# A change to a kernel

A Trainium2 kernel in raw Bass. Each change is traced through the code before it is run; then its result is given, and at the end why.

## The inputs

From the reference program:

~~~python
D_MODEL = 1024
BATCH = 1
SEQ = 256
DEPTH = 1
CHUNK = 64
Q_BLOCK = 128
ATT_HEADS = 8
ATT_HEAD_DIM = 64
ATT_WIDTH = ATT_HEADS * ATT_HEAD_DIM
IDX_HEADS = 8
IDX_DIM = 64
TOPK_MAX = 256
REL_BUCKETS = 32
REL_MAX_DIST = 1024
CONV_CH = 512
CONV_WIDTH = 31
N_BRANCH = 2
PEER_HEADS = 8
N_KEYS = 128
N_EXPERTS = N_KEYS * N_KEYS
PEER_QDIM = 256
PEER_HALF = PEER_QDIM // 2
PEER_TOPK = 16
PEER_TOKEN_BLOCK = 128
PLE_DIM = 256
EPS = 1e-6
IN_WIDTHS = (ATT_WIDTH, ATT_WIDTH, ATT_WIDTH, IDX_HEADS * IDX_DIM, IDX_DIM, IDX_HEADS, 2 * CONV_CH, N_BRANCH * D_MODEL)
IN_TOTAL = 3 * ATT_WIDTH + IDX_HEADS * IDX_DIM + IDX_DIM + IDX_HEADS + 2 * CONV_CH + N_BRANCH * D_MODEL
CTX_LEN = 256
GRID_W = 64
D_MIX = D_MODEL
D_CONV = D_MIX // 2
D_RWKV = D_MIX - D_CONV
RWKV_HEAD = 64
RWKV_HEADS = D_RWKV // RWKV_HEAD
W_LORA = 64
A_LORA = 64
G_LORA = 128
N_DIR = 2
D_FF = ((8 * D_MODEL // 3 + 127) // 128) * 128
PROJ = 3 * D_CONV + 3 * D_RWKV + W_LORA + A_LORA + G_LORA
def setup_inputs(seed=0):
    out = dict(first_inputs(seed))
    for name, value in second_inputs(seed + 1).items():
        if name != "x":
            out[name + "_2"] = value
    return out
def setup_inputs(seed=0):
    import zlib
    import numpy as np
    out = dict(_drawn_inputs(seed))
    spreads = {}
    factors = {'rel_bias': 3.026,
     'b_gate': 5.868,
     'q_norm_g': 3.935,
     'k_norm_g': 4.287,
     'conv_ln_b': 3.869,
     'ple_norm_g': 6.212,
     'ctx_2': 8.0,
     'c_ctx_2': 8.0,
     'ada_b_2': 4.541,
     'rw_w0_2': 3.631,
     'rw_w_up_2': 8.0,
     'rw_a0_2': 2.868,
     'rw_k_k_2': 24.172,
     'rw_k_a_2': 8.0,
     'rw_ln_g_2': 5.931,
     'rw_ln_b_2': 64.0,
     'ffn_conv_b_2': 40.77,
     'norm2_g_2': 3.113}
    for name, (base, spread) in spreads.items():
        noise = np.random.default_rng([zlib.crc32(name.encode()), seed]).standard_normal(out[name].shape)
        drawn = base * np.exp(spread * noise) if base else spread * noise
        out[name] = __import__('jax').numpy.asarray(drawn.astype(out[name].dtype))
    for name, factor in factors.items():
        out[name] = (out[name] * factor).astype(out[name].dtype)
    return out
~~~

## The kernel

This version passes the check below. Parts that the changes do not touch are left out, as marked.

~~~python
from contextlib import ExitStack
import math
import numpy as np
import concourse.bass as bass
from concourse import mybir
F32 = mybir.dt.float32
U32 = mybir.dt.uint32
ALU = mybir.AluOpType
ACT = mybir.ActivationFunctionType
AX_X = mybir.AxisListType.X
P = 128
T = 256
TB = T // P
D = 1024
DC = D // P
# ... lines 16 to 23 left out
PH, NK, PK = 8, 128, 16
NSEL = PH * PK
QUARTERS = 4
HEADS = PH // QUARTERS
NCAND = sum(PK // (a + 1) for a in range(PK))
# ... lines 29 to 41 left out
RING = 9
GROUP = 3
# ... lines 44 to 52 left out
    at, out = 0, {}
# ... lines 54 to 60 left out
    at, out = 0, {}
# ... lines 62 to 69 left out
        at, w = cols[name]
# ... lines 71 to 106 left out
    def part(w, k0, kc, c0, n, at=0):
# ... lines 108 to 144 left out
def build(nc, dram, out_dram):
# ... lines 146 to 149 left out
    with ExitStack() as ctx:
        sems = {}
        def S(name):
            if name not in sems:
                sems[name] = ctx.enter_context(nc.semaphore(name))
            return sems[name]
        def whole(handle, shape):
            return handle[tuple(slice(0, n) for n in shape)]
        def sb(name, shape, dt=F32):
            return whole(ctx.enter_context(nc.sbuf_tensor(name, shape, dt)), shape)
        class Steps:
            def __init__(self, eng, name):
                self.eng, self.sem, self.n = eng, S(name), 0
            def run(self, ins):
                ins.then_inc(self.sem, 1)
                self.n += 1
            def settle(self, behind=0):
                if self.n > behind:
                    self.eng.wait_ge(self.sem, self.n - behind)
            def link(self, ins):
                self.run(ins)
                self.settle()
# ... lines 172 to 175 left out
        actT = sb("actT", [P, DC, T])
# ... lines 177 to 182 left out
        def K(name, p=P):
            at, n = KC[name]
            return const[0:p, at:at + n]
# ... lines 186 to 189 left out
        AUX = whole(ctx.enter_context(nc.psum_tensor("aux", [P, 4, 512], F32)), [P, 4, 512])
# ... lines 191 to 236 left out
        eidx = r.take(TB * NSEL, U32).rearrange("p (b n) -> p b n", b=TB)
# ... lines 238 to 249 left out
        qpT = chunks(16)
        rest = r
        r = Region(ARENA - 3072)
        keysT = r.take(2 * PH * NK).rearrange("p (g n) -> p g n", g=2 * PH)
        gbc = r.take(D)
        r = rest
        sc = [r.take(2 * PH * NK).rearrange("p (g n) -> p g n", g=2 * PH) for _ in range(TB)]
# ... lines 257 to 262 left out
        ci = r.take(HEADS * NCAND).rearrange("p (g n) -> p g n", g=HEADS)
        tsc = r.take(HEADS * PK).rearrange("p (g n) -> p g n", g=HEADS)
        tpos = r.take(HEADS * PK, U32).rearrange("p (g n) -> p g n", g=HEADS)
        tposf = r.take(HEADS * PK).rearrange("p (g n) -> p g n", g=HEADS)
        eq = r.take(PK * NCAND).rearrange("p (g n) -> p g n", g=PK)
        eif = r.take(HEADS * PK)
# ... lines 269 to 331 left out
        r.at = hold
# ... lines 333 to 354 left out
        def bc(ap, *shape):
            while len(ap.shape) < len(shape):
                ap = ap.unsqueeze(len(ap.shape))
            return ap.to_broadcast(list(shape))
        n_parts = [0, 0]
        landed_at = []
        for i, (_, _, parts) in enumerate(tiles):
# ... lines 362 to 379 left out
        def pe_tile(pe, name, buffer=True):
            i = tile_at[name]
            _, width, parts = tiles[i]
            pe.wait_ge(S(f"landed{i % WSLOTS}"), landed_at[i])
            if buffer and i >= 2:
                pe.wait_ge(S(f"freed{i % 2}"), i // 2)
            kc = parts[0][1]
            return ring[:, i % WSLOTS, 0:kc * width].rearrange("p (k n) -> p k n", n=width), G[i % 2]
        def pe_features(pe, name, act, n_chunks=4):
            w, out = pe_tile(pe, name)
            kc = w.shape[1]
            for c in range(n_chunks):
                for k in range(kc):
                    mm = nc.tensor.matmul(out[:, c * T:(c + 1) * T], w[:, k, c * P:(c + 1) * P], act[:, k, :],
                                          start=(k == 0), stop=(k == kc - 1))
            mm.then_inc(S("tile_done"), 1)
# ... lines 396 to 403 left out
        def product(eng, name, chunks=4):
            i = tile_at[name]
            eng.wait_ge(S("tile_done"), i + 1)
            return G[i % 2]
        def freed(name):
            return S(f"freed{tile_at[name] % 2}")
        def feat(ps, n=4):
            return ps[:, 0:n * T].rearrange("p (c t) -> p c t", c=n)
# ... lines 412 to 423 left out
        def act_norm(act, tag, src, dst, col, ready=(), gain=False):
# ... lines 425 to 431 left out
            nc.scalar.activation(stat[:, col + 2:col + 4], stat[:, col:col + 2], ACT.Sqrt, scale=1.0 / D,
                                 bias=K("eps")).then_inc(S("norm_root"), 1)
# ... lines 434 to 437 left out
        def dve_norm(dve, steps, tag, src, dst, col, gain=None, ready=()):
# ... lines 439 to 446 left out
            for b in range(TB) if gain is not None else (1,):
# ... lines 448 to 450 left out
                else:
                    ins = nc.vector.scalar_tensor_tensor(dst[:, b, :], src[:, b, :], r_, gain, ALU.mult, ALU.mult)
# ... lines 453 to 491 left out
        def pe_project(pe):
            pe.wait_ge(S("const_in"), 16)
            pe.wait_ge(S("rel_in"), 32)
            nc.tensor.matmul(AUX[0:AH, 0, 0:3 * P], relb, onehot, start=True, stop=True).then_inc(S("rel_pe"), 1)
# ... lines 496 to 586 left out
        def act_first(act):
# ... lines 588 to 591 left out
            nc.scalar.copy(hbias, AUX[0:AH, 0, 0:3 * P]).then_inc(S("rel_cp"), 1)
# ... lines 593 to 596 left out
            nc.scalar.activation(sg, feat(product(act, "glu_g")), ACT.Sigmoid).then_inc(freed("glu_g"), 1)
            for g, name in enumerate(("q", "k")):
                nc.scalar.copy(qk[:, 2 * g:2 * g + 2, :], toks(product(act, name))).then_inc(freed(name), 1)
            act.wait_ge(freed("k"), tile_at["k"] // 2 + 1)
            act.wait_ge(freed("q"), tile_at["q"] // 2 + 1)
            nc.scalar.activation(qksq, qk, ACT.Square).then_inc(S("qk_sq"), 1)
            nc.scalar.copy(vtok, toks(product(act, "v"))).then_inc(freed("v"), 1)
            act.wait_ge(S("toep_pe"), 1)
            nc.scalar.copy(toep, AUX[:, :, :].rearrange("p i (h t) -> p (i h) t", h=2)).then_inc(S("toep_cp"), 1)
            act.wait_ge(S("qk_ss"), 1)
            nc.scalar.activation(qks, qks, ACT.Sqrt, scale=1.0 / HD, bias=K("eps")).then_inc(S("qk_rt"), 1)
            nc.scalar.copy(qiT, feat(product(act, "qi"))).then_inc(freed("qi"), 1)
            out = product(act, "kiwi")
            nc.scalar.copy(kiT, out[:, 0:T])
            nc.scalar.copy(wi, out[:, 512:512 + TB * AH].rearrange("p (b n) -> p b n", b=TB)).then_inc(freed("kiwi"), 1)
            act.wait_ge(freed("kiwi"), tile_at["kiwi"] // 2 + 1)
            act.wait_ge(freed("qi"), tile_at["qi"] // 2 + 1)
            act.sem_inc(S("qi_cp"), 2)
# ... lines 615 to 623 left out
            def gates_of(i):
# ... lines 625 to 628 left out
                ins.then_inc(freed(f"gate{i}"), 1)
# ... lines 630 to 632 left out
            nc.scalar.activation(lnr, AUX[:, 1, 0:T], ACT.Sqrt, bias=K("eps")).then_inc(S("cv_rt"), 1)
# ... lines 634 to 637 left out
            for b in range(TB):
# ... lines 639 to 644 left out
                nc.scalar.copy(prT[:, 0:m, :], AUX[:, 0:m // 4, :].rearrange("p i (h t) -> p (i h) t", t=P)).then_inc(
                    S("pt_cp"), 1)
                act.wait_ge(S("av_pe"), b + 1)
                nc.scalar.copy(attT[:, :, b * P:(b + 1) * P],
                               AUX[:, 0, :].rearrange("p (c t) -> p c t", c=4)).then_inc(S("av_cp"), 1)
        def dve_first(dve, st):
# ... lines 651 to 661 left out
            dve.wait_ge(freed("glu_g"), tile_at["glu_g"] // 2 + 1)
            nc.vector.tensor_tensor(upad[:, :, TAPS - 1:], ps, sg, ALU.mult).then_inc(freed("glu_a"), 1)
            dve.wait_ge(freed("glu_a"), tile_at["glu_a"] // 2 + 1)
# ... lines 665 to 675 left out
            dve.sem_inc(S("conv_y"), 1)
# ... lines 677 to 683 left out
            nc.vector.tensor_tensor(qk4, qk4, bc(qks, P, 4 * AH, HD), ALU.mult).then_inc(S("qk_n"), 1)
# ... lines 685 to 687 left out
            for b in range(TB):
# ... lines 689 to 691 left out
                st.link(nc.vector.tensor_scalar(score[:, 0:n], logit[:, 0, 0:n], wi[:, b, HEAD[0]:HEAD[0] + 1], None,
                                                ALU.mult))
                for s_ in range(1, AH):
                    w = wi[:, b, HEAD[s_]:HEAD[s_] + 1]
                    ins = nc.vector.scalar_tensor_tensor(score[:, 0:n], logit[:, s_, 0:n], w, score[:, 0:n],
                                                         ALU.mult, ALU.add)
                    if s_ < AH - 1:
                        st.link(ins)
                ins.then_inc(S("ix_score"), 1)
                dve.wait_ge(S("ix_score"), b + 1)
                hide = K("hide").rearrange("p (b t) -> p b t", b=TB)[:, b, 0:n]
                st.link(nc.vector.scalar_tensor_tensor(score[:, 0:n], score[:, 0:n], IDX_SCALE, hide,
                                                       ALU.mult, ALU.add))
                for i in range(TOPK // 8):
                    src = score[:, 0:n] if i == 0 else work[:, b, 0:n]
                    st.link(nc.vector.max(out=top8, in_=src))
                    st.link(nc.vector.match_replace(out=work[:, b, 0:n], in_to_replace=top8, in_values=src,
                                                    imm_value=TAKEN))
                st.link(nc.vector.tensor_scalar(work[:, b, 0:n], work[:, b, 0:n], TAKEN / 3, HIDE,
                                                ALU.is_gt, ALU.mult))
            dve.wait_ge(S("cv_mean"), 1)
            st.link(nc.vector.tensor_tensor(ycv, ycv, AUX[:, 0:1, 0:T].to_broadcast([P, CC, T]), ALU.subtract))
# ... lines 714 to 716 left out
            st.link(nc.vector.reciprocal(lnr, lnr))
            nc.vector.tensor_tensor(ycv, ycv, lnr.unsqueeze(1).to_broadcast([P, CC, T]), ALU.mult).then_inc(S("cv_n"), 1)
            for b in range(TB):
# ... lines 720 to 725 left out
                st.link(nc.vector.tensor_tensor(bias8[:, :, 0:n], toep[:, :, off:off + n],
                                                work[:, b, 0:n].unsqueeze(1).to_broadcast([P, AH, n]), ALU.add))
                dve.wait_ge(S("lg_pe"), b + 1)
                st.link(nc.vector.scalar_tensor_tensor(logit[:, :, 0:n], aux_slots(n), HD ** -0.5, bias8[:, :, 0:n],
                                                       ALU.mult, ALU.add))
                st.link(nc.vector.tensor_reduce(smax, logit[:, :, 0:n], AX_X, ALU.max))
                nc.vector.tensor_tensor(logit[:, :, 0:n], logit[:, :, 0:n], bc(smax, P, AH, n),
                                        ALU.subtract).then_inc(S("lg_sub"), 1)
                dve.wait_ge(S("lg_exp"), b + 1)
                st.link(nc.vector.tensor_reduce(ssum, logit[:, :, 0:n], AX_X, ALU.add))
                st.link(nc.vector.reciprocal(ssum, ssum))
                nc.vector.tensor_tensor(logit[:, :, 0:n], logit[:, :, 0:n], bc(ssum, P, AH, n),
# ... lines 738 to 740 left out
            for i in range(2):
                if i:
                    some(3)
                dve.wait_ge(freed("gate2"), tile_at["gate2"] // 2 + 1)
                dve.wait_ge(freed("gate3"), tile_at["gate3"] // 2 + 1)
                nc.vector.tensor_tensor(mixT[:, 4 * i:4 * i + 4, :], feat(product(dve, f"conv_out{i}")),
                                        gates[:, DC + 4 * i:DC + 4 * i + 4, :], ALU.mult).then_inc(
                                            freed(f"conv_out{i}"), 1)
            for i in range(2):
                some(3)
                nc.vector.tensor_tensor(ysq, feat(product(dve, f"att_out{i}")), gates[:, 4 * i:4 * i + 4, :],
                                        ALU.mult).then_inc(freed(f"att_out{i}"), 1)
                dve.wait_ge(freed(f"att_out{i}"), tile_at[f"att_out{i}"] // 2 + 1)
# ... lines 754 to 759 left out
        def add_product(dve, name, tag, between=None):
            for i in range(2):
# ... lines 762 to 764 left out
                nc.vector.tensor_tensor(dst, toks(product(dve, f"{name}{i}")), dst, ALU.add).then_inc(
                    freed(f"{name}{i}"), 1)
        def wait_freed(eng, name):
            eng.wait_ge(freed(name), tile_at[name] // 2 + 1)
# ... lines 769 to 773 left out
        def pool_first(pool):
# ... lines 775 to 781 left out
            pool.dma_start(keysT, dram["keysT"]).then_inc(S("keys_in"), 16)
# ... lines 783 to 808 left out
        PER_TURN = RING // GROUP
        TURNS, REST = divmod(NSEL, RING)
        GROUPS = PER_TURN * TURNS + 1
        SUMS = AUX[:, 0:2, :]
        assert 0 < REST <= GROUP
        ON_PE = 2
        assert GROUP == ON_PE + 1 and REST == ON_PE
        def pe_summed(b, t, g):
            return t * (PER_TURN * ON_PE) + (GROUPS * b + g) * ON_PE
        def dve_added(b, t, g):
            return t * PER_TURN + ((GROUPS - 1) * b + g)
        def turn_slots(b, t, first=0, count=RING):
            for k in range(first, first + count):
                n = NSEL * b + k
                yield k, n % RING, t * RING + n, t + n // RING + 1
        SELECT_PIECES = 5
        SELECT_TURNS = 20
        def score_bank(quarter, b):
            return 2 * (quarter % 2) + b
        def pe_queries(pe):
            pe_turn(pe, "n2", normed, aux)
            turned(pe, "n2")
            pe.wait_ge(S("keys_in"), 16)
            for i in range(QUARTERS + 1):
                if i < QUARTERS:
                    pe_features(pe, f"peer_q{i}", actT)
                if i:
                    wait_freed(pe, f"peer_q{i - 1}")
                    for b in range(TB):
                        if i > 2:
                            pe.wait_ge(S("sc_cp"), TB * (i - 3) + b + 1)
                        for g in range(4 * i - 4, 4 * i):
                            mm = nc.tensor.matmul(AUX[:, score_bank(i - 1, b), (g % 4) * P:(g % 4 + 1) * P],
                                                  qpT[:, g, b * P:(b + 1) * P], keysT[:, g, :], start=True, stop=True)
                        mm.then_inc(S("sc_pe"), 1)
        def act_queries(act):
            wait_freed(act, "mix_out0")
            act_norm(act, "n2", xres, normed, 8, ready=[("dve_mixed", 1), ("ada_used", 6 * DC)], gain=True)
            copy_turned(act, "n2", aux, None, None, actT, 0)
            for i in range(QUARTERS + 1):
                if i < QUARTERS:
                    nc.scalar.copy(qpT[:, 4 * i:4 * i + 4, :], feat(product(act, f"peer_q{i}"))).then_inc(
                        freed(f"peer_q{i}"), 1)
                if i:
                    for b in range(TB):
                        act.wait_ge(S("sc_pe"), TB * (i - 1) + b + 1)
                        nc.scalar.copy(sc[b][:, 4 * i - 4:4 * i, :],
                                       AUX[:, score_bank(i - 1, b), :].rearrange("p (g n) -> p g n", n=P)).then_inc(
                            S("sc_cp"), 1)
        def act_select(act, b, quarter):
            for _ in range(SELECT_PIECES - 1):
                yield
            act.wait_ge(S("gate_sub"), QUARTERS * b + quarter + 1)
            nc.scalar.activation(tsc, tsc, ACT.Exp).then_inc(S("gate_exp"), 1)
            yield
        def dve_queries(dve, st):
            wait_freed(dve, "mix_out0")
            wait_freed(dve, "mix_out1")
            dve.sem_inc(S("dve_mixed"), 1)
            dve.wait_ge(S("gbc_in"), 16)
            dve_norm(dve, st, "n2", xres, normed, 8, gain=gbc)
            copy_turned_plain(dve, "n2")
            for part, n in ((slice(0, 2 * DC), 2), (slice(2 * DC, 6 * DC), 1)):
                dst = modT[:, part, 0:n]
                bias = C("ada_b", part.start, part.stop - part.start)
                st.run(nc.vector.tensor_tensor(dst, dst, bc(bias, P, part.stop - part.start, n), ALU.add))
            st.settle()
            for g, first, n, gain in NORMS.values():
                ins = nc.vector.scalar_tensor_tensor(scaleT[:, g, :], modT[:, first + DC:first + 2 * DC, n], 1.0,
# ... lines 878 to 881 left out
        def copy_turned_plain(dve, tag):
            for i in (1, 3):
                dve.wait_ge(S("turn_pe"), so_far(tag, DC // 2, i + 1))
                nc.vector.tensor_copy(actT[:, 2 * i:2 * i + 2, :],
                                      aux[i].rearrange("p (c t) -> p c t", c=2)).then_inc(S("turn_dve"), 1)
        def dve_select(dve, st, b, quarter):
            heads = range(quarter * PH // QUARTERS, (quarter + 1) * PH // QUARTERS)
            n_h = len(heads)
            n_s = 2 * n_h
            scores = sc[b][:, 2 * heads[0]:2 * heads[-1] + 2, :]
            turn = QUARTERS * b + quarter
            dve.wait_ge(S("sc_cp"), TB * quarter + b + 1)
            for g in range(n_s):
                st.run(nc.vector.max(out=sv[:, g, 0:8], in_=scores[:, g, :]))
            st.settle()
            for g in range(n_s):
                st.run(nc.vector.max_index(out=si[:, g, 0:8], in_max=sv[:, g, 0:8], in_values=scores[:, g, :]))
                st.run(nc.vector.match_replace(out=sc2[:, g, :], in_to_replace=sv[:, g, 0:8],
                                               in_values=scores[:, g, :], imm_value=TAKEN))
            st.settle()
            yield
            for g in range(n_s):
                st.run(nc.vector.max(out=sv[:, g, 8:16], in_=sc2[:, g, :]))
            st.settle()
            for g in range(n_s):
                st.run(nc.vector.max_index(out=si[:, g, 8:16], in_max=sv[:, g, 8:16], in_values=sc2[:, g, :]))
            st.settle()
            yield
            st.link(nc.vector.tensor_copy(sif, si))
            v = sv.rearrange("p (h s) k -> p h s k", s=2)
            ix = sif.rearrange("p (h s) k -> p h s k", s=2)
            at = 0
            for a in range(PK // 2):
                n = PK // (a + 1)
                st.run(nc.vector.tensor_tensor(cs[:, :, at:at + n], v[:, :, 0, a:a + 1].to_broadcast([P, n_h, n]),
                                               v[:, :, 1, 0:n], ALU.add))
                st.run(nc.vector.scalar_tensor_tensor(ci[:, :, at:at + n],
                                                      ix[:, :, 0, a:a + 1].to_broadcast([P, n_h, n]), float(NK),
                                                      ix[:, :, 1, 0:n], ALU.mult, ALU.add))
                at += n
            n = PK // 2
            st.run(nc.vector.tensor_tensor(cs[:, :, at:at + n], v[:, :, 0, n:PK],
                                           v[:, :, 1, 0:1].to_broadcast([P, n_h, n]), ALU.add))
            st.run(nc.vector.scalar_tensor_tensor(ci[:, :, at:at + n], ix[:, :, 0, n:PK], float(NK),
                                                  ix[:, :, 1, 0:1].to_broadcast([P, n_h, n]), ALU.mult, ALU.add))
            st.settle()
            yield
            for h in range(n_h):
                st.run(nc.vector.max(out=tsc[:, h, 0:8], in_=cs[:, h, :]))
            st.settle()
            for h in range(n_h):
                st.run(nc.vector.max_index(out=tpos[:, h, 0:8], in_max=tsc[:, h, 0:8], in_values=cs[:, h, :]))
                st.run(nc.vector.match_replace(out=cs2[:, h, :], in_to_replace=tsc[:, h, 0:8], in_values=cs[:, h, :],
                                               imm_value=TAKEN))
            st.settle()
            for h in range(n_h):
                st.run(nc.vector.max(out=tsc[:, h, 8:16], in_=cs2[:, h, :]))
            st.settle()
            for h in range(n_h):
                st.run(nc.vector.max_index(out=tpos[:, h, 8:16], in_max=tsc[:, h, 8:16], in_values=cs2[:, h, :]))
            st.settle()
            st.link(nc.vector.tensor_copy(tposf, tpos))
            yield
            for h in range(n_h):
                st.link(nc.vector.tensor_tensor(eq, K("iota").unsqueeze(1).to_broadcast([P, PK, NCAND]),
                                                bc(tposf[:, h, :], P, PK, NCAND), ALU.is_equal))
                st.link(nc.vector.tensor_tensor(eq, eq, ci[:, h:h + 1, :].to_broadcast([P, PK, NCAND]), ALU.mult))
                st.link(nc.vector.tensor_reduce(eif[:, h * PK:(h + 1) * PK], eq, AX_X, ALU.add))
            es = slice(heads[0] * PK, (heads[-1] + 1) * PK)
            nc.vector.tensor_copy(eidx[:, b, es], eif).then_inc(S("eidx_ok"), 1)
            st.link(nc.vector.tensor_copy(gsum, tsc[:, :, 0]))
            nc.vector.tensor_tensor(tsc, tsc, bc(gsum, P, n_h, PK), ALU.subtract).then_inc(
                S("gate_sub"), 1)
            dve.wait_ge(S("gate_exp"), turn + 1)
            st.link(nc.vector.tensor_reduce(gsum, tsc, AX_X, ALU.add))
            st.link(nc.vector.reciprocal(gsum, gsum))
            nc.vector.tensor_tensor(gate[:, b, es].rearrange("p (h k) -> p h k", h=n_h), tsc,
                                    bc(gsum, P, n_h, PK), ALU.mult).then_inc(S("gates_done"), 1)
            dve.wait_ge(S("gates_done"), turn + 1)
            yield
        def pool_rows(pool):
            for n in range(TB * NSEL):
                b, i = divmod(n, NSEL)
                if i % (NSEL // QUARTERS) == 0:
                    pool.wait_ge(S("eidx_ok"), QUARTERS * b + i // (NSEL // QUARTERS) + 1)
                if n >= RING:
                    former = divmod(n - RING, NSEL)
                    t, k = divmod(former[1], RING)
                    g, j = divmod(k, GROUP)
                    if j == ON_PE:
                        pool.wait_ge(S("row_added"), dve_added(former[0], t, g) + 1)
                    else:
                        pool.wait_ge(S("row_used"), pe_summed(former[0], t, g) + j + 1)
                nc.gpsimd.indirect_dma_start(
                    out=rows[:, n % RING, :], out_offset=None, in_=dram["experts"],
                    in_offset=bass.IndirectOffsetOnAxis(ap=eidx[:, b, i:i + 1], axis=0),
                ).then_inc(S(f"row{n % RING}"), 16)
        def dve_group(dve, b, t, g, count):
            for k, pos, n, filled in turn_slots(b, t, g * GROUP, count):
                dve.wait_ge(S(f"row{pos}"), filled * 16)
                j = k - g * GROUP
# ... lines 983 to 986 left out
            nc.vector.tensor_tensor(acts[:, g, 0:count], gelu[:, g, 0:count],
                                    gate[:, b, bass.ds(t * RING + g * GROUP, count)], ALU.mult).then_inc(S("acts_ok"), 1)
            if count == GROUP:
# ... lines 990 to 993 left out
                nc.vector.scalar_tensor_tensor(xres[:, b, :], rows[:, pos, D:2 * D], acts[:, g, ON_PE:GROUP],
                                               xres[:, b, :], ALU.mult, ALU.add).then_inc(S("row_added"), 1)
        def act_group(act, b, t, g, count):
# ... lines 997 to 999 left out
            for k, pos, n, filled in turn_slots(b, t, g * GROUP, count):
                j = k - g * GROUP
                if j < ON_PE:
                    nc.scalar.activation(diag[:, pos, :], K("ident"), ACT.Copy,
                                         scale=acts[:, g, j:j + 1]).then_inc(S("diag_ok"), 1)
        def pe_group(pe, b, t, g, count):
            for k, pos, n, filled in turn_slots(b, t, g * GROUP, count):
                j = k - g * GROUP
# ... lines 1008 to 1016 left out
        def groups_of_rows(eng, group, b, first, last):
            while first < last:
                t, g = divmod(first, PER_TURN)
# ... lines 1020 to 1022 left out
                elif g or t == 0 or last - first < 2 * PER_TURN:
                    group(eng, b, t, g, GROUP)
                    first += 1
                else:
                    end = min(last // PER_TURN, TURNS)
                    with eng.Fori(t, end) as i:
                        for g in range(PER_TURN):
                            group(eng, b, i, g, GROUP)
                    first = PER_TURN * end
        def pe_rows(pe, b, first, last):
            if first == 0:
                if b:
                    pe.wait_ge(S("sums_read"), b)
                else:
                    pe.wait_ge(S("sc_cp"), 4 * TB)
# ... lines 1038 to 1043 left out
        def act_ple(act):
            act_norm(act, "n3", xres, normed, 16, ready=[("sums_read", TB)])
            copy_turned(act, "n3", aux, lambda c: C("ple_g", c), None, actT, 0)
            for i in range(2):
                nc.scalar.activation(sgate[:, :, 512 * i:512 * (i + 1)], toks(product(act, f"ple_gate{i}")),
                                     ACT.Sigmoid).then_inc(freed(f"ple_gate{i}"), 1)
        def dve_ple(dve, st):
            dve_norm(dve, st, "n3", xres, normed, 16, ready=[("sums_read", TB)])
            copy_turned(dve, "n3", aux, lambda c: C("ple_g", c), None, actT, 1)
            for i in range(2):
                cols = slice(512 * i, 512 * (i + 1))
                wait_freed(dve, f"ple_gate{i}")
                st.link(nc.vector.tensor_tensor(sgate[:, :, cols], pproj[:, :, cols], sgate[:, :, cols], ALU.mult))
                nc.vector.tensor_tensor(xres[:, :, cols], xres[:, :, cols], sgate[:, :, cols],
                                        ALU.add).then_inc(S("ple_ok"), 1)
        def pe_ple(pe):
            pe_turn(pe, "n3", normed, aux, ready=[("sums_read", TB)])
            turned(pe, "n3")
            for i in range(2):
                pe_tokens(pe, f"ple_gate{i}", actT)
        def act_ple_proj(act):
# ... lines 1065 to 1067 left out
            for i in range(2):
                nc.scalar.copy(pproj[:, :, 512 * i:512 * (i + 1)], toks(product(act, f"ple_proj{i}"))).then_inc(
                    freed(f"ple_proj{i}"), 1)
# ... lines 1071 to 1081 left out
        NORMS = dict(x1=(0, 0, 0, "norm1_g"), ctx=(1, 0, 1, "norm1_g"), x2=(2, 3 * DC, 0, "norm2_g"))
# ... lines 1083 to 1090 left out
        def act_ctx_load(act):
            act.wait_ge(S("sc_pe"), QUARTERS * TB)
            act_load(act, "ctx", ctok, dram["ctx"].rearrange("(b p) d -> p b d", p=P))
        def act_ctx_norm(act):
            act.wait_ge(S("gates_done"), QUARTERS * TB)
# ... lines 1096 to 1098 left out
        def modulated(norm):
            g, first, n, _ = NORMS[norm]
# ... lines 1101 to 1152 left out
        def act_scan_common(act, m, t):
            yield
            act.wait_ge(S(t + "vt_pe"), 1)
            nc.scalar.copy(m.vtok, toks(m.wide[1])).then_inc(S(t + "vt_cp"), 1)
# ... lines 1157 to 1159 left out
        def dve_scan_common(dve, st, m, t):
# ... lines 1161 to 1167 left out
            nc.vector.tensor_scalar(m.e, feat(m.wide[0]), float(HD), 1e-24, ALU.mult, ALU.max).then_inc(S(t + "kk_max"), 1)
# ... lines 1169 to 1211 left out
        def act_direction(act, m, t, d):
# ... lines 1213 to 1239 left out
            for i, dst in ((1, m.atok), (3, m.ktok)):
                act.wait_ge(S(t + "tok_pe"), 3 * d + i)
                nc.scalar.copy(dst, toks(m.wide[0])).then_inc(S(t + "tok_a"), 1)
                yield
        def dve_direction(dve, st, m, t, d):
# ... lines 1245 to 1247 left out
            if d == 0:
                st.settle()
                dve.sem_inc(S(t + "free_ok"), 1)
# ... lines 1251 to 1257 left out
            ins = nc.vector.tensor_tensor(by_chunk(m.y), bc(m.pc, P, RC * NCH, CH), by_chunk(m.cum), ALU.subtract)
            if d:
                st.link(ins)
                yield STEP
                ins = nc.vector.tensor_tensor(m.cum, m.y, m.L, ALU.add)
# ... lines 1263 to 1292 left out
            dve.sem_inc(S(t + "prep"), 1)
# ... lines 1294 to 1300 left out
        def pe_pair(pe, m, t, d, j):
# ... lines 1302 to 1332 left out
            for n in range(SOLVE_LEVELS):
                for g in range(2):
                    bk = banks_of(full, g)
                    AT, A, _, X = m.group[g][:4]
# ... lines 1337 to 1348 left out
            for g in range(2):
                part, bk = slice(64 * g, 64 * g + 64), banks_of(full, g)
                X = m.group[g][3]
# ... lines 1352 to 1377 left out
        def act_pair(act, m, t, d, j):
            full, pair = m.full, 2 * d + j
            sv_ = Solve(act, full)
            for g in range(2):
                X = m.group[g][3]
# ... lines 1383 to 1388 left out
                nc.scalar.copy(X[:, :, 0:HD], src).then_inc(sv_.sem("act", g), 1)
            yield
            for g in range(2):
                X = m.group[g][3]
# ... lines 1393 to 1396 left out
            for n in range(SOLVE_LEVELS - 1):
                for g in range(2):
                    bk = banks_of(full, g)
                    for i, name in enumerate(("ST", "S")):
# ... lines 1401 to 1403 left out
                        nc.scalar.copy(m.group[g][i], four_of(bk[i])).then_inc(sv_.sem("act", g), 1)
# ... lines 1405 to 1413 left out
        def dve_pair(dve, st, m, t, d, j):
# ... lines 1415 to 1435 left out
            for n in range(SOLVE_LEVELS):
                for g in range(2):
                    X = m.group[g][3]
# ... lines 1439 to 1442 left out
            for g in range(2):
# ... lines 1444 to 1449 left out
                if full:
# ... lines 1451 to 1457 left out
                    else:
                        ins = nc.vector.tensor_tensor(dst, dst, src, ALU.add)
# ... lines 1460 to 1518 left out
        def act_ctx_in(act):
# ... lines 1520 to 1526 left out
            nc.scalar.copy(ctx_m.k, feat(product(act, "ctx_k"))).then_inc(freed("ctx_k"), 1)
# ... lines 1528 to 1530 left out
            nc.scalar.copy(ctx_m.v, feat(product(act, "ctx_v"))).then_inc(freed("ctx_v"), 1)
            act_lora(act, ctx_m, "c", "ctx_lora")
            yield
        def act_lora(act, m, t, name):
# ... lines 1535 to 1538 left out
            nc.scalar.copy(m.lora[64:P, 0, :], ps[64:P, 0:T]).then_inc(freed(name), 1)
# ... lines 1540 to 1566 left out
        def act_x_in(act):
# ... lines 1568 to 1570 left out
            def take(name, dst):
                nc.scalar.copy(dst, feat(product(act, name))).then_inc(freed(name), 1)
# ... lines 1573 to 1586 left out
        def dve_x_in(dve, st):
# ... lines 1588 to 1600 left out
            nc.vector.tensor_tensor(u, u, ps, ALU.mult).then_inc(freed("x_cx"), 1)
# ... lines 1602 to 1652 left out
        def pe_chain_x(pe):
            steps = pe_chain(pe, x_m, "x")
# ... lines 1655 to 1664 left out
        def dve_chain_x(dve, st):
# ... lines 1666 to 1670 left out
            dve.sem_inc(S("rk_ok"), 1)
            steps = dve_chain(dve, st, m, "x")
# ... lines 1673 to 1681 left out
        def act_y(act):
            act.wait_ge(S("gn_var"), 1)
            nc.scalar.activation(x_m.e, feat(GV), ACT.Sqrt, bias=K("gn_eps")).then_inc(S("gn_rt"), 1)
        def dve_y(dve, st):
            m = x_m
            for g in range(2):
                part = slice(64 * g, 64 * g + 64)
                dve.wait_ge(S("y_pe"), g + 1)
                st.run(nc.vector.tensor_tensor(m.yT[part], m.yT[part], feat(G[g])[part], ALU.add))
            st.settle()
            dve.sem_inc(S("y_ok"), 1)
            dve.wait_ge(S("gn_mean"), 1)
            st.link(nc.vector.tensor_tensor(m.yT, m.yT, AUX[:, 0:2, :].rearrange("p i (c t) -> p (i c) t", t=T),
# ... lines 1695 to 1697 left out
            st.link(nc.vector.reciprocal(m.e, m.e))
            st.link(nc.vector.tensor_tensor(m.yT, m.yT, m.e, ALU.mult))
# ... lines 1700 to 1704 left out
            nc.vector.tensor_tensor(mixed2[:, RC:, :], m.yT, AUX[:, 2:4, :].rearrange("p i (c t) -> p (i c) t", t=T),
                                    ALU.mult).then_inc(S("rw_ok"), 1)
            add_gated(dve, st, "rw_out", 0, [m.cum, m.L])
        def add_gated(dve, st, name, gate_, temps):
            dve.wait_ge(S("act_load"), act_loaded("gate"))
            for i in range(2):
                tmp = temps[i].rearrange("p c t -> p (c t)").rearrange("p (b n) -> p b n", b=TB)
                cols = slice(512 * i, 512 * (i + 1))
                nc.vector.tensor_tensor(tmp, toks(product(dve, f"{name}{i}")),
                                        gatebc[:, gate_:gate_ + 1, cols].to_broadcast([P, TB, 512]),
                                        ALU.mult).then_inc(freed(f"{name}{i}"), 1)
                wait_freed(dve, f"{name}{i}")
                nc.vector.tensor_tensor(xres[:, :, cols], xres[:, :, cols], tmp, ALU.add).then_inc(S(name + "_ok"), 1)
        def pe_ff(pe):
            pe_turn(pe, "n5", normed, aux, ready=[("rw_out_ok", 2)])
            turned(pe, "n5")
            for i in range(FC // 2):
                pe_features(pe, f"up{i}", actT)
            n_tiles = (FC + 3) // 4
            for i in range(n_tiles):
                w, _ = pe_tile(pe, f"down{i}", buffer=False)
# ... lines 1726 to 1736 left out
        def act_ff(act):
            act_norm(act, "n5", xres, normed, 40, ready=[("rw_out_ok", 2)])
            gain, shift = modulated("x2")
            copy_turned(act, "n5", aux, gain, shift, actT, 0)
            act.wait_ge(S("img_zero"), 1)
            act_load(act, "fg", fgbc, dram["final_g"].partition_broadcast(P))
            for i in range(FC // 2):
                ps = product(act, f"up{i}")
# ... lines 1745 to 1747 left out
                for c in range(2):
                    nc.scalar.copy(img[:, at + c, 1:GR + 1, 1:GW + 1],
# ... lines 1750 to 1754 left out
        def dve_ff(dve, st):
            st.link(nc.vector.memset(img, 0.0))
            dve.sem_inc(S("img_zero"), 1)
            dve_norm(dve, st, "n5", xres, normed, 40, ready=[("rw_out_ok", 2)])
            gain, shift = modulated("x2")
            copy_turned(dve, "n5", aux, gain, shift, actT, 1)
            for i in range(FC // 2):
                at = 2 * (i % 2)
                dve.wait_ge(S("img_ok"), 2 * i + 2)
                for tap in range(9):
                    dy, dx = divmod(tap, 3)
# ... lines 1766 to 1778 left out
                ps = product(dve, f"up{i}")
                dve.wait_ge(S("fsil_ok"), 2 * i + 2)
                ins = nc.vector.tensor_tensor(ffT[:, 2 * i:2 * i + 2, :], fsil[:, at:at + 2, :],
                                              ps[:, 512:1024].rearrange("p (c t) -> p c t", c=2), ALU.mult)
                ins.then_inc(freed(f"up{i}"), 1)
                wait_freed(dve, f"up{i}")
                dve.sem_inc(S("ff_ok"), 2)
        def dve_end(dve, st):
            last = f"down{(FC + 3) // 4 - 1}"
            for b in range(TB):
                dve.wait_ge(S("tile_done"), tile_at[last] + 1 + b)
                st.link(nc.vector.tensor_tensor(normed[:, b, :], AUX[:, 2 * b:2 * b + 2, :].rearrange("p i n -> p (i n)"),
# ... lines 1791 to 1802 left out
        def stage(pe=None, act=None, dve=None, pieces=1):
            order.append(("stage", dict(pe=pe, act=act, dve=dve), pieces))
# ... lines 1805 to 1808 left out
            yield one(pe_scan_common, act_scan_common, dve_scan_common, 2)
            for d in range(2):
                yield one(pe_direction, act_direction, dve_direction, 5, d)
                for j in range(TB):
                    yield one(pe_pair, act_pair, dve_pair, 3 + SOLVE_LEVELS, d, j, rest=1)
            yield one(pe_chain, None, dve_chain, NCH)
        def select_stage(b, quarter):
            return dict(act=lambda act: act_select(act, b, quarter), dve=lambda dve, st: dve_select(dve, st, b, quarter),
                        pieces=SELECT_PIECES)
        stage(pe=pe_project)
        stage(pe=pe_attention)
        stage(pe=pe_mix, act=act_first, dve=dve_first)
        stage(pe=pe_queries, act=act_queries, dve=dve_queries)
        stage(act=act_modulation)
        stage(act=act_ctx_load)
        stage(**select_stage(0, 0))
        beside = [select_stage(b, q) for b in range(TB) for q in range(QUARTERS) if b or q]
        at_select = [[(i, k)] if k != 2 else [(i, 2), (i, 3)]
                     for i, f in enumerate(beside) for k in range(f["pieces"]) if k != 3]
        n_first = len(beside)
        beside += [dict(act=act_ctx_norm, dve=dve_ctx_norm, pieces=1),
                   dict(pe=pe_ctx_in, act=act_ctx_in, dve=dve_ctx_in, pieces=7)]
        beside += list(scan_stages(ctx_m, "c"))
        beside += [dict(pe=pe_ple_proj, act=act_ple_proj, pieces=2, joined=(0,))]
        pieces = [[] for _ in range(SELECT_TURNS)]
        for n, p in enumerate(at_select):
            pieces[n * SELECT_TURNS // len(at_select)] += p
        for i, f in enumerate(beside[n_first:], n_first):
            for k in range(f["pieces"]):
                if k in f.get("joined", ()):
                    pieces[-1].append((i, k))
                else:
                    pieces.append([(i, k)])
            pieces += [[]] * f.get("rest", 0)
        n_groups = TB * GROUPS
        assert len(pieces) < n_groups, len(pieces)
        order.append(("beside", beside, pieces))
        stage(pe=pe_ple, act=act_ple, dve=dve_ple)
        stage(pe=pe_x_in, act=act_x_in, dve=dve_x_in)
        last = 2 + SOLVE_LEVELS
        for j, act_at, dve_at in ((0, range(5, last + 1), range(0, 6)), (1, range(0, 1), range(2, last + 1))):
            stage(pe=lambda pe, j=j: pe_pair(pe, x_m, "x", 0, j),
                  act=lambda act, j=j, at=act_at: woven(act_pair(act, x_m, "x", 0, j), back["act"], at),
                  dve=lambda dve, st, j=j, at=dve_at: woven(dve_pair(dve, st, x_m, "x", 0, j), back["dve"], at))
        stage(pe=lambda pe: back["pe"], act=lambda act: back["act"], dve=lambda dve, st: back["dve"])
        for j in range(TB):
            stage(pe=lambda pe, j=j: pe_pair(pe, x_back, "x", 1, j), act=lambda act, j=j: act_pair(act, x_back, "x", 1, j),
                  dve=lambda dve, st, j=j: dve_pair(dve, st, x_back, "x", 1, j))
        stage(pe=pe_chain_x, dve=dve_chain_x)
        stage(pe=pe_y, act=act_y, dve=dve_y)
        stage(pe=pe_ff, act=act_ff, dve=dve_ff)
        stage(act=act_end, dve=dve_end)
        def run_order(engine, call, rows_of, rows_end):
            for kind, *what in order:
                if kind == "stage":
                    functions, _ = what
                    if functions[engine] is not None:
                        for _ in call(functions[engine]) or ():
                            pass
                    continue
                beside, pieces = what
                going = [call(f[engine]) if f.get(engine) is not None and f["pieces"] > 1 else f.get(engine)
                         for f in beside]
                lag = 0 if engine == "pe" else 1
                turn = 0
                while turn < n_groups:
                    b, first = divmod(turn, GROUPS)
                    at = turn - lag
                    if len(pieces) + lag <= turn < (b + 1) * GROUPS:
# ... lines 1878 to 1880 left out
                    rows_of(b, first, last)
                    if last == GROUPS:
                        rows_end(b)
                    for i, k in pieces[at] if 0 <= at < len(pieces) else ():
# ... lines 1885 to 1887 left out
                        elif going[i] is not None:
                            for _ in call(going[i]) or ():
                                pass
                    turn += last - first
        block = ctx.enter_context(nc.Block())
        @block.sync
        def _(sp):
# ... lines 1895 to 1898 left out
        def _(pe):
            run_order("pe", lambda f: f(pe), lambda b, i, j: pe_rows(pe, b, i, j), lambda b: None)
        @block.scalar
        def _(act):
            run_order("act", lambda f: f(act), lambda b, i, j: groups_of_rows(act, act_group, b, i, j), lambda b: None)
        @block.vector
        def _(dve):
            st = Steps(dve, "dve_steps")
# ... lines 1907 to 1909 left out
        def _(pool):
            pool_first(pool)
            pool_rows(pool)
def kernel(**inputs):
# ... lines 1914 to 1921 left out
        at, n = C_[name]
# ... lines 1923 to 1943 left out
    arrays = {
# ... lines 1945 to 1949 left out
        "keysT": np.ascontiguousarray(a["peer_sub_keys"][0].reshape(2 * PH, NK, P).transpose(2, 0, 1)),
# ... lines 1951 to 1969 left out
~~~

## The check

Each version is built for the chip and then run in the instruction-level simulator with its race detector on. The run must end, and the outputs must be finite and agree with the reference within bounds. A version can fail by a data race, a semaphore race, a deadlock, NaN or inf, wrong values, a read of memory that it has not written, or a refusal by the build. The simulator fills memory that was never written with NaN and refuses most reads of bytes that still belong to an earlier tile.

## Change 1, to the kernel above

~~~diff
--- before.py
+++ after.py
@@ -907,6 +907,8 @@
                 st.run(nc.vector.max_index(out=si[:, g, 8:16], in_max=sv[:, g, 8:16], in_values=sc2[:, g, :]))
             st.settle()
             yield
+            if turn:
+                dve.wait_ge(S("eidx_ok"), turn)
             st.link(nc.vector.tensor_copy(sif, si))
             v = sv.rearrange("p (h s) k -> p h s k", s=2)
             ix = sif.rearrange("p (h s) k -> p h s k", s=2)
@@ -942,13 +944,8 @@
             st.settle()
             st.link(nc.vector.tensor_copy(tposf, tpos))
             yield
-            for h in range(n_h):
-                st.link(nc.vector.tensor_tensor(eq, K("iota").unsqueeze(1).to_broadcast([P, PK, NCAND]),
-                                                bc(tposf[:, h, :], P, PK, NCAND), ALU.is_equal))
-                st.link(nc.vector.tensor_tensor(eq, eq, ci[:, h:h + 1, :].to_broadcast([P, PK, NCAND]), ALU.mult))
-                st.link(nc.vector.tensor_reduce(eif[:, h * PK:(h + 1) * PK], eq, AX_X, ALU.add))
+            dve.sem_inc(S("tpos_ok"), 1)
             es = slice(heads[0] * PK, (heads[-1] + 1) * PK)
-            nc.vector.tensor_copy(eidx[:, b, es], eif).then_inc(S("eidx_ok"), 1)
             st.link(nc.vector.tensor_copy(gsum, tsc[:, :, 0]))
             nc.vector.tensor_tensor(tsc, tsc, bc(gsum, P, n_h, PK), ALU.subtract).then_inc(
                 S("gate_sub"), 1)
@@ -959,9 +956,28 @@
                                     bc(gsum, P, n_h, PK), ALU.mult).then_inc(S("gates_done"), 1)
             dve.wait_ge(S("gates_done"), turn + 1)
             yield
+        def pool_indices(pool, steps, turn):
+            b, quarter = divmod(turn, QUARTERS)
+            pool.wait_ge(S("tpos_ok"), turn + 1)
+            for h in range(HEADS):
+                steps.link(nc.gpsimd.tensor_tensor(eq, K("iota").unsqueeze(1).to_broadcast([P, PK, NCAND]),
+                                                   bc(tposf[:, h, :], P, PK, NCAND), ALU.is_equal))
+                steps.link(nc.gpsimd.tensor_tensor(eq, eq, ci[:, h:h + 1, :].to_broadcast([P, PK, NCAND]), ALU.mult))
+                steps.link(nc.gpsimd.tensor_reduce(eif[:, h * PK:(h + 1) * PK], eq, AX_X, ALU.add))
+            es = slice(quarter * HEADS * PK, (quarter + 1) * HEADS * PK)
+            nc.gpsimd.tensor_copy(eidx[:, b, es], eif).then_inc(S("eidx_ok"), 1)
         def pool_rows(pool):
+            steps = Steps(pool, "pool_steps")
+            rows_of = NSEL // QUARTERS
+            n_turns = TB * QUARTERS
+            picks = {0: [0]}
+            for turn in range(1, n_turns):
+                at = min(GROUP * (SELECT_TURNS * turn // (n_turns - 1) + 1) + RING, rows_of * turn)
+                picks.setdefault(at, []).append(turn)
             for n in range(TB * NSEL):
                 b, i = divmod(n, NSEL)
+                for turn in picks.get(n, ()):
+                    pool_indices(pool, steps, turn)
                 if i % (NSEL // QUARTERS) == 0:
                     pool.wait_ge(S("eidx_ok"), QUARTERS * b + i // (NSEL // QUARTERS) + 1)
                 if n >= RING:
~~~

### Trace

1. Hunks in order.
   - `dve_select` gains `if turn: dve.wait_ge(S("eidx_ok"), turn)` before `sif` and `ci` are written.
   - The per-head `eq`/`eif` loop leaves DVE. `dve.sem_inc(S("tpos_ok"), 1)` takes its place, and DVE no longer writes `eidx`.
   - New `pool_indices` runs that loop on Pool with a new semaphore `pool_steps`. It reads `tposf`, `ci` and `iota`, writes `eq`, `eif` and `eidx`, and increments `eidx_ok`.
   - `pool_rows` calls it at the row counts held in `picks`.

2. Constants. RING is 9, GROUP is 3, and NSEL = 128 = 14*9+2, so TURNS is 14, REST is 2 and GROUPS is 43. HEADS is 2. NCAND = 16+8+5+4+3+2+2+2+8 = 50, so `eq` is 16*50 = 800 words per partition.

3. Operand legality on Pool. `eq`, `ci`, `tposf`, `eif`, `eidx` and `const` are SBUF, so the ban on Pool touching PSUM is not met. The `tensor_tensor` patterns are three-dimensional fp32 with partitions in dim 0, and the reduction runs along the free axis. The Trainium skill's GPSIMD page describes Pool elementwise work and a Pool reduction, though its measured reduction is along partitions. It gives no rule against the free axis, and a small risk of refusal stays open.

4. Are the dependent Pool operations ordered? The same page warns that consecutive Pool instructions are no barrier between the cores. Each of the three operations per head goes through `steps.link`, which increments `pool_steps` and waits for the full count. Per turn the count rises by 6: to 6 after turn 0, 30 after turn 4 and 48 after turn 7. Only Pool increments it. The `eidx` copy starts after the last reduction has settled.

5. Who provides the inputs? `ci` is settled in piece 2. `tposf` comes from `st.link(nc.vector.tensor_copy(tposf, tpos))`. `tpos_ok` follows both, so its value turn+1 means both have landed. `iota` was loaded before DVE used const data such as `hide`, and `tpos_ok` carries that order if the left-out DVE wait is there.

6. Does the next quarter overwrite `ci` or `tposf` too early? For turn 1, piece 2 first waits `eidx_ok` >= 1, which is the last Pool instruction of turn 0. Turn 4 waits for 4 and turn 7 for 7. The `tposf` write in piece 3 comes later still. Pool's reads of the previous quarter are over by then, so this suspicion closes on the added wait.

7. Can Pool overwrite `eif` while the previous `eidx` copy reads it? The copy of turn t increments `eidx_ok` to t+1. DVE waits for that in turn t+1 before it raises `tpos_ok` to t+2, and Pool waits for t+2. The chain closes it. The increments of `eidx_ok` come only from Pool, in turn order.

8. `picks` by hand. Turn 0 is at n=0. Turn 1 is at min(3*(2+1)+9, 32) = 18. Turn 2 is at 3*6+9 = 27. Turn 4 is at 3*(11+1)+9 = 45. Turn 7 is at 3*(20+1)+9 = 72. The row waits ask `eidx_ok` >= 2 at n=32, >= 3 at n=64 and >= 8 at n=224. Each index quarter is computed before its first gather.

9. Deadlock through the ring? `at_select` has 7*4 = 28 entries over 20 turns.
   - Turn 1: piece 4 is entry 3, slot 2, reached by DVE at its turn 3 after group 3 (rows 9 to 11). Pool waits for it after issuing row 17, so the rows are there.
   - Turn 4: piece 4 is entry 15, slot 10, DVE turn 11, rows through 35. Pool waits only at n=45.
   - Turn 7: piece 4 is entry 27, slot 19, DVE turn 20, rows through 62. Pool waits at n=72.
   - Reverse direction: DVE in turn 7 piece 2 (entry 26, slot 18, DVE turn 19) needs `eidx_ok` 7. Turn 6 is picked at 3*(17+1)+9 = 63, and row 62 before it needs row 53 released, which is group 17. DVE releases that row in its own group 17, which it runs before this piece, and ACT and PE reach that group without this piece. No cycle appears.

10. The removed block also carried an order outwards. Before the change, the DVE reads of `ci`, `tposf` and `eq` were linked ahead of `gates_done`. Now `gates_done` follows `tpos_ok`, `gate_sub`, `gate_exp`, a short reduction and a reciprocal, and does not depend on the same turn's `eidx_ok`. Which code uses `gates_done` as a release? `act_ctx_norm` starts with `act.wait_ge(S("gates_done"), QUARTERS * TB)`, which is 8. DVE's own context norm had only queue order and its linked steps before it.

11. Is Pool's turn 7 finished by then? `tpos_ok` reaches 8 at DVE turn 20. Pool then runs six linked operations, four of them two-input on 800 elements. At about 2.6 cycles per element on the GPSIMD page, each of those four takes about 1.7 us. Neither engine waits for `eidx_ok` 8 after that. The context norm is piece 20, run at ACT and DVE turn 21 on rows 63 to 65, which were issued before n=72. Context input pieces 0 and 1 follow at turns 22 and 23, rows 66 to 71, also issued already. The first row that Pool issues behind turn 7 is row 72, in group 24. So on ACT and DVE three pieces can run beside Pool's use of `ci`, `tposf` and `eq`.

12. Do those pieces write the same bytes? The scratch comes from the region `r`. `act_ctx_load` waits for `sc_pe` while the norm waits for `gates_done`, so context buffers are laid over the query and selection storage. The exact offsets are in left-out lines. From `qpT` (4096 words), `sc` (4096) and the small lists, `eq` lies roughly 9300 words after the start of `qpT`. Early context outputs may or may not reach it, so the overlap in the window is likely but not shown.

13. Weighing. The handshake between DVE and Pool is sound in both directions, and the ring does not lock. The weak place is the release after the last quarter: `gates_done` 8 no longer means that the scratch is idle, and up to row 72 nothing else says so. If a context write in that window lands on `eq`, `ci`, `tposf` or `eif`, the race detector should report it. The forecast leans to a data race, with a pass possible if the early context buffers lie elsewhere.

Verdict before the run: it fails with a data race (chance of passing: 44 in 100).

### Result

The version was refused by the build.

~~~text
AssertionError: tensor_tensor on nc.gpsimd: is_equal with in0 dt.float32, in1 dt.float32 and out dt.float32 has no Pool-engine datapath: with a floating-point out the Pool engine runs only pow, or add, subtract and mult on floating-point inputs (neuron-cc: NCC_IBIR766 "the Pool engine only supports pow/add/subtract/mult for float TensorTensor", or NCC_IXCG966 / NCC_IXCG083 when in0 is a 32- or 64-bit integer); use nc.vector.tensor_tensor
  line 1925, in build: @block.gpsimd
  line 1928, in _: pool_rows(pool)
  line 980, in pool_rows: pool_indices(pool, steps, turn)
  line 963, in pool_indices: steps.link(nc.gpsimd.tensor_tensor(eq, K("iota").unsqueeze(1).to_broadcast([P, PK, NCAND]),
~~~

## Trying a fix

The message names `pool_indices` line 963: `nc.gpsimd.tensor_tensor` asks for `is_equal` with `in0`, `in1` and `out` all fp32. For floating tensor-tensor work Pool has only pow, add, subtract and mult. The change set this off by renaming the DVE comparison to Pool; its later multiply is allowed. A repair must build the same 0/1 mask while the work stays on Pool. Subtracting position from iota is exact on these small integers, and comparing with the immediate 0.0 in `tensor_scalar` leaves the refused form. No other printed Pool line compares two tensors. The release in trace steps 10 to 12 is mended too: `gates_done` 8 does not cover Pool's turn 7, so a context write likely races. One DVE wait for `eidx_ok` 8 restores that order.

~~~diff
--- before.py
+++ after.py
@@ -951,4 +951,6 @@
                 S("gate_sub"), 1)
             dve.wait_ge(S("gate_exp"), turn + 1)
+            if turn == TB * QUARTERS - 1:
+                dve.wait_ge(S("eidx_ok"), turn + 1)
             st.link(nc.vector.tensor_reduce(gsum, tsc, AX_X, ALU.add))
             st.link(nc.vector.reciprocal(gsum, gsum))
@@ -962,5 +964,6 @@
             for h in range(HEADS):
                 steps.link(nc.gpsimd.tensor_tensor(eq, K("iota").unsqueeze(1).to_broadcast([P, PK, NCAND]),
-                                                   bc(tposf[:, h, :], P, PK, NCAND), ALU.is_equal))
+                                                   bc(tposf[:, h, :], P, PK, NCAND), ALU.subtract))
+                steps.link(nc.gpsimd.tensor_scalar(eq, eq, 0.0, None, ALU.is_equal))
                 steps.link(nc.gpsimd.tensor_tensor(eq, eq, ci[:, h:h + 1, :].to_broadcast([P, PK, NCAND]), ALU.mult))
                 steps.link(nc.gpsimd.tensor_reduce(eif[:, h * PK:(h + 1) * PK], eq, AX_X, ALU.add))
~~~

Equal positions give difference 0 and mask 1, all others mask 0, so values stay exact. Each turn now has 8 linked Pool steps. The new DVE wait should not lock: Pool reaches turn 7 after issuing row 71, which needs row 62 of group 20, and DVE finished that group before this piece. The remaining risks are that the build also refuses the Pool scalar comparison or the free-axis `tensor_reduce`, which the first refusal would have hidden. A pass is somewhat likelier than not. Chance of passing: 60 in 100.

The patched version was refused by the build.

~~~text
AssertionError: assertion failed: (engine == EngineType::DVE &&
matches!(axis, AxisListType::X | AxisListType::XY | AxisListType::XYZ |
AxisListType::XYZW)) ||
(engine == EngineType::Pool &&
matches!(axis, AxisListType::C | AxisListType::XYZWC))
  line 1928, in build: @block.gpsimd
  line 1931, in _: pool_rows(pool)
  line 983, in pool_rows: pool_indices(pool, steps, turn)
  line 969, in pool_indices: steps.link(nc.gpsimd.tensor_reduce(eif[:, h * PK:(h + 1) * PK], eq, AX_X, ALU.add))
~~~

### A second try, on top of the first

The run shows that the first fault is gone: line 969 comes after the subtraction, the scalar comparison and the multiply, and the build now stops there. This second fault was hidden by the first. The assertion allows DVE the axes X, XY, XYZ and XYZW, and Pool only C and XYZWC. The change moved `tensor_reduce(eif..., eq, AX_X, ALU.add)` to Pool, so it asks for X on Pool. It is the only printed Pool reduction. A repair has to sum the 50 candidates of each row on Pool without that instruction. Folding by `tensor_tensor` add, a form the first message allows, takes the widths 50, 25, 13, 7, 4, 2, 1: six adds, each of whose halves are disjoint. A copy of column 0 fills `eif`. Returning the reduction to DVE would need another handshake per head.

~~~diff
--- before.py
+++ after.py
@@ -967,5 +967,11 @@
                 steps.link(nc.gpsimd.tensor_scalar(eq, eq, 0.0, None, ALU.is_equal))
                 steps.link(nc.gpsimd.tensor_tensor(eq, eq, ci[:, h:h + 1, :].to_broadcast([P, PK, NCAND]), ALU.mult))
-                steps.link(nc.gpsimd.tensor_reduce(eif[:, h * PK:(h + 1) * PK], eq, AX_X, ALU.add))
+                w = NCAND
+                while w > 1:
+                    half = w // 2
+                    steps.link(nc.gpsimd.tensor_tensor(eq[:, :, 0:half], eq[:, :, 0:half], eq[:, :, w - half:w],
+                                                       ALU.add))
+                    w -= half
+                steps.link(nc.gpsimd.tensor_copy(eif[:, h * PK:(h + 1) * PK], eq[:, :, 0]))
             es = slice(quarter * HEADS * PK, (quarter + 1) * HEADS * PK)
             nc.gpsimd.tensor_copy(eidx[:, b, es], eif).then_inc(S("eidx_ok"), 1)
~~~

Each row has at most one nonzero product, so folding returns the same expert index exactly. At an odd width the middle column stays in the kept part. Each head takes 10 linked steps and each turn 20, 160 in all, and every fold waits for the previous one. The eidx_ok counts and the wait before gates_done stay. Left-out users of the scratch or an unseen ordering gap are the remaining risk, smaller than the chance of a pass. Chance of passing: 80 in 100.

The patched version passed the check.

The run confirms that `tensor_scalar` with `is_equal`, the folding adds and the copy build and give right values, in the simulator and not on a chip. The patch cures both refusals and keeps all the index work on Pool. No run tested the `eidx_ok` 8 wait alone, and its race rests on left-out offsets. It gives up DVE running past Pool's turn 7; waits at the start of both context norms could serve instead.

## Why change 1 failed

Two build rules decide the case, each stated by its refusal. For a `tensor_tensor` with a floating-point output, Pool takes pow, or add, subtract and mult on floating-point inputs. A `tensor_reduce` along free axes alone belongs to DVE, and Pool reduces only along `C` or `XYZWC`. Before the change the compare and the reduction both stood on `nc.vector`, which protected them.

On a chip. The build refuses this version, so no program exists and nothing reaches a chip.

The trace in hindsight. Step 3 went wrong. It checked memory space, dtype and pattern ("the ban on Pool touching PSUM is not met") but never the ALU operation. The diff itself moves `ALU.is_equal` with float operands from `nc.vector` to `nc.gpsimd`. Its one doubt, the reduction, was well placed but rated "a small risk": the first try's run was refused there. The Trainium skill's GPSIMD page, in its engine selection table, sends a reduction along the free dimension to VectorE.

The recounts of steps 2, 8, 9 and 11 hold.

Steps 10 to 12 correctly see that `gates_done` reaching 8 no longer implies that Pool's turn 7 is finished. Step 12 then calls the overlap "likely" on an estimated offset and no shown context address. Step 13 rests the forecast on it, although a refusal by the build precedes any race. No run reached that race without the added wait, so it is neither shown nor excluded. The patched version closes the order in any case, since DVE waits for `eidx_ok` 8 before the last `gates_done`.

To carry over. When a change moves an instruction from the Vector engine to Pool, check the ALU operation together with its input and output dtypes, and the axis of a reduction, for that engine, beyond memory space and shape, before tracing semaphores.
